# A change to a kernel

A Trainium2 kernel in Tile. Each change is traced through the code before it is run; then its result is given, and at the end why.

## The inputs

From the reference program:

~~~python
D_MODEL = 1024
BATCH = 1
SEQ = 512
DEPTH = 1
ATT_HEADS = 16
ATT_KV_HEADS = 2
ATT_HEAD_DIM = 64
WINDOW = 128
ATT_BLOCK = 128
SSD_EXPAND = 2
SSD_D_INNER = SSD_EXPAND * D_MODEL
SSD_HEAD_DIM = 64
SSD_HEADS = SSD_D_INNER // SSD_HEAD_DIM
SSD_GROUPS = 4
SSD_STATE = 128
SSD_CONV = 4
SSD_CHUNK = 128
FFN_HIDDEN = -(-8 * D_MODEL // (3 * 256)) * 256
LN_EPS = 1e-5
RMS_EPS = 1e-5
DEEPNORM_ALPHA = (2 * DEPTH) ** 0.25
DEEPNORM_BETA = (8 * DEPTH) ** -0.25
Q_DIM = ATT_HEADS * ATT_HEAD_DIM
KV_DIM = ATT_KV_HEADS * ATT_HEAD_DIM
BC_DIM = SSD_GROUPS * SSD_STATE
CONV_DIM = SSD_D_INNER + 2 * BC_DIM
IN_SIZES = (Q_DIM, KV_DIM, KV_DIM, SSD_D_INNER, SSD_D_INNER, BC_DIM, BC_DIM, SSD_HEADS, 2 * D_MODEL)
IN_DIM = sum(IN_SIZES)
kernel_name = 'hybrid_ssd_swa_sink_alibi_deepnorm'
~~~

The reference program's inputs, by name, type and shape:

~~~text
x: float32 [1, 512, 1024]
ln_in_g: float32 [1024]
ln_in_b: float32 [1024]
w_in: float32 [1, 1024, 8480]
conv_w: float32 [1, 4, 3072]
conv_b: float32 [1, 3072]
dt_bias: float32 [1, 32]
a_log: float32 [1, 32]
d_skip: float32 [1, 32]
ssd_norm_w: float32 [1, 2048]
att_sinks: float32 [1, 16]
w_ssd_out: float32 [1, 2048, 1024]
w_att_out: float32 [1, 1024, 1024]
w_mix_out: float32 [1, 1024, 1024]
ln_mix_g: float32 [1, 1024]
ln_mix_b: float32 [1, 1024]
w_ffn_gate: float32 [1, 1024, 2816]
w_ffn_up: float32 [1, 1024, 2816]
w_ffn_down: float32 [1, 2816, 1024]
ln_ffn_g: float32 [1, 1024]
ln_ffn_b: float32 [1, 1024]
~~~

## The kernel

This version passes the check below. Parts that the changes do not touch are left out, as marked.

~~~python
from contextlib import ExitStack
from functools import partial
import numpy as np
import concourse.bass as bass
import concourse.tile as tile
from concourse import mybir
from concourse.masks import make_identity
from concourse._compat import with_exitstack
F32 = mybir.dt.float32
F32R = mybir.dt.float32r
I32 = mybir.dt.int32
AF = mybir.ActivationFunctionType
ALU = mybir.AluOpType
AX = mybir.AxisListType
P = 128
S = 512
D = 1024
NT = S // P
KD = D // P
NQ = 8
NG = 4
NH = 32
NF = 22
EPS = 1e-5
ALPHA = 2.0 ** 0.25
BIG = 1e30
LAST = 7
RAW = 4
F_ATT = (2.0, 2.0, 0.5, 5.5, 1.0)
F_SSD = ((6.0, 6.0, 6.0), (6.0, 6.0, 6.0), (6.0, 6.0, 6.0), (5.0, 5.0, 5.0))
F_END = (12.0, 4.0, 8.0)
U_K, U_V, U_Q = 0, 1, 2
U_XBC = 10
U_Z = 34
U_GA = 50
U_GB = 58
U_YB = 66
U_YA = 74
U_MIX = 90
U_FG = 98
U_FU = 120
U_FD = 142
N_UNITS = 164
C_CW = 0
C_CB = 96
C_DS = 120
C_NW = 136
C_DTB = 152
C_LN = 153
N_COLS = 201
@with_exitstack
def kernel_body(
# ... lines 53 to 59 left out
    sinks: bass.AP,
    ln_in: bass.AP,
    ln_mix: bass.AP,
    ln_ffn: bass.AP,
    out: bass.AP,
):
    nc = tc.nc
    ctx.enter_context(tc.manual_schedule(engines={mybir.EngineType.PE}))
    PSUM = bass.MemoryType.PSUM
    def pool(name, bufs=1, **kw):
        return tc.tile_pool(name=name, bufs=bufs, reuse_waits="tile", **kw)
    def gap(pl, size):
        pl.tile([P, size // 4], F32, name="gap", tag=f"gap{size}")
    const = ctx.enter_context(pool("const"))
    wp = ctx.enter_context(pool("wp"))
    dram = ctx.enter_context(tc.tile_pool(name="dram", bufs=1, space=bass.MemoryType.DRAM))
    ident = const.tile([P, P], F32, name="ident")
    make_identity(nc, ident)
    tri = const.tile([P, P], F32, name="tri")
    nc.gpsimd.memset(tri, 1.0)
    nc.gpsimd.affine_select(
        out=tri, in_=tri, pattern=[[1, P]], compare_op=ALU.is_ge, fill=0.0,
        base=0, channel_multiplier=-1,
    )
    ones = const.tile([P, P], F32, name="ones")
    nc.gpsimd.memset(ones, 1.0)
    ones_r = const.tile([P, P], F32R, name="ones_r")
    nc.scalar.copy(out=ones_r, in_=ones)
    eps_t = const.tile([P, 1], F32, name="eps_t")
    nc.gpsimd.memset(eps_t, EPS)
    pc = const.tile([P, N_COLS], F32, name="pc")
    class Units:
        def __init__(self, order, ahead, slots):
            self.order, self.ahead, self.slots = order, ahead, slots
            self.raws, self.split, self.nload, self.nsplit, self.pos = {}, {}, 0, 0, 0
        def load(self, upto):
            while self.nload < min(upto, len(self.order)):
                w = wp.tile([P, D], F32, name="w_raw", tag="w_raw", bufs=RAW)
                nc.sync.dma_start(out=w, in_=wall[self.order[self.nload]])
                self.raws[self.nload] = w
                self.nload += 1
        def prepare(self, upto, eng=None, copy=None):
            while self.nsplit < min(upto, len(self.order)):
                self.load(self.nsplit + RAW)
                w = self.raws.pop(self.nsplit)
                slot = self.slots(self.nsplit, self.order[self.nsplit])
                if len(slot) == 2:
                    hi, lo = slot
                else:
                    pl, tag, bufs = slot
                    hi = pl.tile([P, D], F32R, name="w_hi", tag=tag + "h", bufs=bufs)
                    lo = pl.tile([P, D], F32R, name="w_lo", tag=tag + "l", bufs=bufs)
                (copy or nc.scalar.copy)(out=hi, in_=w)
                self.last = (eng or nc.vector).tensor_sub(out=lo, in0=w, in1=hi.bitcast(F32))
                self.split[self.nsplit] = (hi, lo)
                self.nsplit += 1
        def next(self, unit, kt=KD, ahead=None):
            assert self.order[self.pos] == unit, (self.pos, self.order[self.pos], unit)
            self.prepare(self.pos + (self.ahead if ahead is None else ahead))
            self.pos += 1
            return tuple(a.rearrange("p (k n) -> p k n", k=kt) for a in self.split.pop(self.pos - 1))
    def mm3(ps, lhs, rhs, start, stop):
        (lh, ll), (rh, rl) = lhs, rhs
        nc.tensor.matmul(ps, lh, rh, start=start, stop=False)
        nc.tensor.matmul(ps, lh, rl, start=False, stop=False)
        nc.tensor.matmul(ps, ll, rh, start=False, stop=stop)
    class Filler:
        def __init__(self):
            self.q, self.done, self.owed = [], set(), 0.0
        def add(self, name, gen):
            self.q.append((name, gen))
        def step(self):
            while self.q:
                name, gen = self.q[0]
                try:
                    next(gen)
                    return True
                except StopIteration:
                    self.q.pop(0)
                    self.done.add(name)
            return False
        def fill(self, us):
            self.owed += us / 0.65
            while self.owed >= 1.0 and self.step():
                self.owed -= 1.0
            self.owed = min(self.owed, 1.0)
        def need(self, name):
            while name not in self.done:
                if not self.step():
                    assert name in self.done, name
                self.owed -= 1.0
    def ln_stats(pl, src, between=None, cuts=(0, 512, 1024)):
        n = len(cuts) - 1
        st = pl.tile([P, 4, 6], F32, name="ln_st", tag="ln_st", bufs=2)[:, 0:n]
        for i in range(n):
            nc.vector.bn_stats(out=st[:, i], in_=src[:, cuts[i]:cuts[i + 1]])
            if i == 0 and between:
                between()
        mv = pl.tile([P, 2], F32, name="ln_mv", tag="ln_mv", bufs=3)
        nc.vector.bn_aggr(out=mv, in_=st)
        rs = pl.tile([P, 1], F32, name="ln_rs", tag="ln_rs", bufs=3)
        nc.scalar.activation(rs, mv[:, 1:2], AF.Sqrt, bias=eps_t, scale=1.0)
        return mv[:, 0:1], rs
    def normalize(src, mean, rs):
        nc.vector.tensor_scalar(
            out=src, in0=src, scalar1=mean, scalar2=rs, op0=ALU.subtract, op1=ALU.mult)
    def affine(src, dst, gb):
        first = nc.gpsimd.tensor_mul(dst, src, gb[:, 0])
        nc.gpsimd.tensor_add(dst, dst, gb[:, 1])
        return first
    def load_gb(gb, ap, eng=nc.sync):
        eng.dma_start(out=gb, in_=ap.unsqueeze(0).broadcast_to([P, 2, D]))
    def transposed_k(pp, f, srcs, k, ln, hi, lo, lo_eng, on_act=False, between=None):
        n = len(srcs) * P
        ps = pp.tile([P, n], F32, name="ps_tr", tag="ax")
        for i, t in enumerate(srcs):
            nc.tensor.transpose(ps[:, i * P:(i + 1) * P], t[:, k * P:(k + 1) * P], ident)
            if between:
                between(i)
        g = pc[:, C_LN + 16 * ln + k:C_LN + 16 * ln + k + 1]
        b = pc[:, C_LN + 16 * ln + 8 + k:C_LN + 16 * ln + 8 + k + 1]
        nc.scalar.activation(hi, ps, AF.Identity, bias=b, scale=g)
        if on_act:
            nc.scalar.activation(f, ps, AF.Identity, bias=b, scale=g)
        else:
            nc.vector.tensor_scalar(out=f, in0=ps, scalar1=g, scalar2=b, op0=ALU.mult, op1=ALU.add)
        return lo_eng.tensor_sub(out=lo, in0=f, in1=hi.bitcast(F32))
    def split_to(hi, lo, src):
        nc.scalar.copy(out=hi, in_=src)
        return nc.vector.tensor_sub(out=lo, in0=src, in1=hi.bitcast(F32))
    h_d = dram.tile([S, D], F32, name="h_d")
    a_d = dram.tile([P, P], F32, name="a_d")
    e_d = dram.tile([P, P], F32, name="e_d")
    def xbc(g):
        return [U_XBC + 16 + g, U_XBC + 20 + g] + [U_XBC + 4 * g + t for t in range(4)]
    x0 = xbc(0)
    order = [U_K, U_V, U_Q, U_Q + 1, U_Q + 2]
    for t in range(3, NQ):
        order += [x0.pop(0), U_Q + t]
    order += x0
    order += [U_GB + f for f in range(KD)]
    order += [U_YB + f for f in range(KD)]
    for g in range(NG):
        if g + 1 < NG:
            order += xbc(g + 1)
        order += [U_Z + 4 * g + t for t in range(4)]
# ... lines 206 to 208 left out
    units = Units(
        order, 3, lambda i, u: (kv_w[:, 2 * i], kv_w[:, 2 * i + 1]) if i < 2 else (wp, "w_", 3))
    p1 = ctx.enter_context(ExitStack())
    ph1 = p1.enter_context(pool("ph1"))
    psA = p1.enter_context(tc.tile_pool(name="psA", bufs=3, space=PSUM, reuse_waits="tile"))
    psX = p1.enter_context(tc.tile_pool(name="psX", bufs=5, space=PSUM, reuse_waits="tile"))
    hT_hi = ph1.tile([P, KD, S], F32R, name="hT_hi")
    hT_lo = ph1.tile([P, KD, S], F32R, name="hT_lo")
    filler = Filler()
    fill, need = filler.fill, filler.need
    def axt(shape, name):
        return psX.tile(shape, F32, name=name, tag="ax")
    def acc_tile(name):
        return psA.tile([P, S], F32, name=name, tag="mm")
    def product(unit, a_hi, a_lo, evac):
        ps = acc_tile("ps_mm")
        hi, lo = units.next(unit)
        for k in range(KD):
            mm3(ps, (hi[:, k], lo[:, k]), (a_hi[:, k], a_lo[:, k]), k == 0, k == KD - 1)
            if k == KD - 1:
                evac(ps)
            yield
    def cols(t):
        return t.rearrange("p (g j c t) -> p g j c t", g=NG, j=2, c=NT)
    dtv = const.tile([P, P], F32, name="dtv")
    dec = const.tile([P, P], F32, name="dec")
    cdec = const.tile([P, P], F32, name="cdec")
    nac = const.tile([P, P], F32, name="nac")
    gap(const, 32)
    def dt_chain(dtr, ps):
        nc.scalar.activation(dtr, ps[0:NH], AF.Identity, bias=pc[0:NH, C_DTB:C_DTB + 1], scale=1.0)
        nc.vector.tensor_add(dtr, dtr, ps[NH:2 * NH])
        yield
        w = ph1.tile([P, 9 * P], F32, name="dt_w", tag="tB")
        xd, ee, ss, s2, pl, dA, acT, eT, ea = (w[:, i * P:(i + 1) * P] for i in range(9))
        ea = ea[:, 0:NH]
        pst = axt([P, NT, NH], "ps_dtT")
        for c in range(NT):
            nc.tensor.transpose(pst[:, c], dtr[:, c * P:(c + 1) * P], ident[0:NH, 0:NH])
        xd5 = cols(xd)
        pst5 = pst.rearrange("p c (g t j) -> p g j c t", g=NG, t=4)
        for g in range(NG):
            nc.vector.tensor_copy(xd5[:, g], pst5[:, g])
        nc.vector.scalar_tensor_tensor(out=ee, in0=xd, scalar=-1.0, in1=xd, op0=ALU.mult, op1=ALU.min)
        first = nc.scalar.activation(ee, ee, AF.Exp)
        nc.vector.tensor_scalar_add(ss, ee, 2.0)
        nc.vector.reciprocal(ss, ss)
# ... lines 256 to 290 left out
    def g_xbc(g, i):
        if i < 2:
            unit_i = 16 + 4 * i + g
            dst = ph1.tile([P, S], F32, name="bc_f", tag="bc", bufs=4)
        else:
            unit_i = 4 * g + i - 2
            dst = ph1.tile([P, S], F32, name="xs_f", tag="xs", bufs=8)
        xbc_t[g, i] = dst
        def evac(ps):
            acc = ph1.tile([P, S], F32, name="cacc", tag="cacc", bufs=2) if g > 0 else dst
            cw = C_CW + 4 * unit_i
            nc.scalar.activation(
                acc, ps, AF.Identity, bias=pc[:, C_CB + unit_i:C_CB + unit_i + 1], scale=pc[:, cw + 3:cw + 4])
            for d in range(1, 4):
                nc.vector.scalar_tensor_tensor(
                    out=acc[:, d:], in0=ps[:, :S - d], scalar=pc[:, cw + 3 - d:cw + 4 - d],
                    in1=acc[:, d:], op0=ALU.mult, op1=ALU.add)
            if g > 0:
                nc.scalar.activation(dst, acc, AF.Silu)
        yield from product(U_XBC + unit_i, hT_hi, hT_lo, evac)
    at_stack = ExitStack()
    at = at_stack.enter_context(pool("att", side="right"))
    x_sb = at.tile([P, NT, D], F32, name="x_sb", tag="attT_lo")
    kv_w = at.tile([P, 4, D], F32R, name="kv_w", tag="attT_hi")
    wdt_sb = at.tile([P, KD, NH], F32, name="wdt_sb")
    wdt_r = at.tile([P, KD, P], F32R, name="wdt_r")
    wdt_hi, wdt_lo = wdt_r[:, :, 0:NH], wdt_r[:, :, NH:2 * NH]
    nc.gpsimd.memset(wdt_r[:, :, 2 * NH:].bitcast(F32), 0.0)
    kd = [at.tile([P, 2, S], F32R, name=f"kd{i}") for i in range(2)]
    v_sb = at.tile([P, NT, P], F32, name="v_sb")
    q_t = {}
    def evac_q(t, ps):
        q_t[t] = at.tile([P, 2, S], F32R, name="q_f", tag="q_f", bufs=2)
        for j in range(2):
            own, other = (slice(64 * h, 64 * h + 64) for h in (j, 1 - j))
            nc.scalar.mul(out=q_t[t][own, j], in_=ps[own], mul=0.125)
            nc.vector.scalar_tensor_tensor(
                out=q_t[t][other, j], in0=ps[own], scalar=0.125, in1=q_t[t][own, j].bitcast(F32),
                op0=ALU.mult, op1=ALU.subtract)
    def g_q(t):
        yield from product(U_Q + t, hT_hi, hT_lo, lambda ps: evac_q(t, ps))
    def g_gb(f):
        yield from product(
            U_GB + f, hT_hi, hT_lo, lambda ps: nc.scalar.copy(out=tB[:, f], in_=ps))
    def g_yb(f):
        yield from product(
            U_YB + f, attT_hi, attT_lo,
            lambda ps: nc.vector.tensor_tensor(out=tB[:, f], in0=tB[:, f], in1=ps, op=ALU.mult))
    def scores(t):
        kv, q = t // 4, q_t[t]
        bp = at.tile([P, 2, 2, P], F32, name="bp", tag="bp", bufs=2)
# ... lines 342 to 344 left out
        sc = at.tile([P, 2, NT, P], F32, name="sc", tag="sc", bufs=2)
# ... lines 346 to 351 left out
                    def keys(a):
                        return a.unsqueeze(1).broadcast_to([a.shape[0], 2, P]) if n == 0 else a
# ... lines 354 to 365 left out
        nm = at.tile([P, 2, NT], F32, name="nm", tag="nm", bufs=2)
# ... lines 367 to 370 left out
        es = at.tile([P, 2, NT], F32, name="es", tag="es", bufs=2)
# ... lines 372 to 374 left out
        sm = at.tile([P, 2, NT], F32, name="sm", tag="sm", bufs=2)
# ... lines 376 to 388 left out
    def weighted_values(t):
        kv, sc = t // 4, att_p.pop(t)
        pT = at.tile([P, 2, 7, P], F32, name="pT", tag="pT", bufs=1)
# ... lines 392 to 402 left out
        ps = axt([P, S], "ps_o")
# ... lines 404 to 421 left out
    rel_i = at.tile([P, 2, P], I32, name="rel_i")
    relm = at.tile([P, 2, P], F32, name="relm")
    beyond = at.tile([P, P], I32, name="beyond")
    def keep(a, past, fill):
        sign = 1 if past else -1
        nc.gpsimd.affine_select(
            out=a, in_=a, pattern=[[sign, P]], compare_op=ALU.is_ge, fill=fill, base=-int(past),
            channel_multiplier=-sign)
    nc.gpsimd.iota(rel_i, pattern=[[P, 2], [-1, P]], base=0, channel_multiplier=1)
    nc.gpsimd.tensor_copy(relm, rel_i)
    keep(relm[:, 0], False, 0.0)
    keep(relm[:, 1], True, 0.0)
    nc.gpsimd.tensor_add(relm[:, 1], relm[:, 1], relm[:, 0])
    keep(relm[:, 0], False, BIG)
    nc.gpsimd.memset(beyond.bitcast(F32), 1.0)
    keep(beyond.bitcast(F32), True, 0.0)
    for ti in range(NT):
        for o in range(2 if ti == 0 else 1):
            os = slice(o * 512, (o + 1) * 512) if ti == 0 else slice(0, D)
            nc.sync.dma_start(out=x_sb[:, ti, os], in_=x[ti * P:(ti + 1) * P, os])
    nc.sync.dma_start(out=wdt_sb, in_=wdt)
    nc.sync.dma_start(out=pc, in_=pcol)
    units.load(3)
    w = []
    ps_warm = acc_tile("ps_warm")[:, 0:P]
    ps = [axt([P, S], "ps_dt"), axt([P, S], "ps_k"), acc_tile("ps_v"), acc_tile("ps_q")]
    f_t = at.tile([P, 3, S], F32, name="f_t", tag="pT")
    x_t = [x_sb[:, ti] for ti in range(NT)]
    def warm_up(n):
        for _ in range(n):
            nc.tensor.transpose(ps_warm, ident, ident)
    def hT_tile(k, **kw):
        return transposed_k(psX, f_t[:, k % 3], x_t, k, 0, hT_hi[:, k], hT_lo[:, k], nc.vector, **kw)
    with tc.manual_schedule(engines={mybir.EngineType.DVE, mybir.EngineType.Activation}):
        nc.scalar.activation(at.tile([P, 1], F32, name="root"), eps_t, AF.Sqrt)
        warm_up(40)
        nmr = at.tile([P, NT + 1], F32, name="nmr")
        def row_scale(ti, mean, rs):
            nc.vector.reciprocal(rs, rs)
            nc.vector.scalar_tensor_tensor(
                out=nmr[:, ti:ti + 1], in0=mean, scalar=-1.0, in1=rs, op0=ALU.mult, op1=ALU.mult)
            nc.scalar.activation(x_t[ti], x_t[ti], AF.Identity, bias=nmr[:, ti:ti + 1], scale=rs)
        def act_stats(src):
            junk = f_t.rearrange("p a b -> p (a b)")[:, 0:D]
            mv = at.tile([P, 2], F32, name="ln_mv", tag="ln_mv", bufs=3)
            nc.scalar.activation(junk, src, AF.Identity, scale=1.0 / D, accum_out=mv[:, 0:1])
            nm = nmr[:, NT:NT + 1]
            nc.scalar.mul(out=nm, in_=mv[:, 0:1], mul=-1.0)
            nc.scalar.activation(junk, src, AF.Square, bias=nm, accum_out=mv[:, 1:2])
            rs = at.tile([P, 1], F32, name="ln_rs", tag="ln_rs", bufs=3)
            nc.scalar.activation(rs, mv[:, 1:2], AF.Sqrt, bias=eps_t, scale=1.0 / D)
            return mv[:, 0:1], rs
        row_scale(0, *ln_stats(at, x_t[0]))
        st1 = act_stats(x_t[1])
# ... lines 476 to 479 left out
        nc.vector.reciprocal(st3[1], st3[1])
        for a in (slice(0, 256), slice(256, D)):
            normalize(x_t[3][:, a], *st3)
        units.prepare(1)
        hT_tile(0, between=lambda i: warm_up(36 * (i == 0)))
        nc.scalar.copy(out=wdt_hi, in_=wdt_sb)
        nc.vector.tensor_sub(out=wdt_lo, in0=wdt_sb, in1=wdt_hi.bitcast(F32))
        units.prepare(2)
        hT_tile(1)
        units.prepare(3)
        w += [units.next(u, ahead=0) for u in (U_K, U_V, U_Q)]
        def part(k, o, a, b):
            nc.tensor.matmul(ps[o], w[o - 1][a][:, k], (hT_hi, hT_lo)[b][:, k],
                             start=k + a + b == 0, stop=k == KD - 1 and b == 1)
        def part_dt(k, b):
            nc.tensor.matmul(ps[0], wdt_r[:, k], (hT_hi, hT_lo)[b][:, k],
                             start=k + b == 0, stop=k == KD - 1 and b == 1)
        for o, a, b in ((1, 0, 0), (1, 1, 0), (2, 0, 0), (1, 0, 1), (2, 0, 1)):
            part(0, o, a, b)
        part_dt(0, 0)
        part_dt(0, 1)
        part(0, 2, 1, 0)
        for k in range(KD):
            if k > 0:
                for o in (1, 2):
                    for a in range(2):
                        part(k, o, a, 0)
                part_dt(k, 0)
                if k == 1:
                    part(0, 3, 0, 0)
                    part(0, 3, 0, 1)
                part(k, 3, 0, 0)
                part_dt(k, 1)
                for o in (1, 2):
                    part(k, o, 0, 1)
                if k == 1:
                    part(0, 3, 1, 0)
                part(k, 3, 1, 0)
                part(k, 3, 0, 1)
            if k + 2 < KD:
                dve_ins = hT_tile(k + 2)
            if k in (3, 5):
                units.prepare(4 + k // 5)
    for ti in range(NT):
        nc.gpsimd.dma_start(out=h_d[ti * P:(ti + 1) * P], in_=x_sb[:, ti])
    al_b = at.tile([P, NH], F32, name="al_b")
    snk = at.tile([P, 16], F32, name="snk")
    nsnk = at.tile([P, 16], F32, name="nsnk")
    gap(at, 320)
    nc.sync.dma_start(out=al_b, in_=a_log.unsqueeze(0).broadcast_to([P, NH]))
    nc.sync.dma_start(out=snk, in_=sinks.unsqueeze(0).broadcast_to([P, 16]))
    with tc.issue_after(dve_ins.ins):
        nc.vector.tensor_scalar_mul(nsnk, snk, -1.0)
    dtc = dt_chain(at.tile([NH, S], F32, name="dtr"), ps[0])
    next(dtc)
    def evac_k(kv):
        own = slice(64 * kv, 64 * kv + 64)
        for half in (own, slice(64 - 64 * kv, 128 - 64 * kv)):
            nc.scalar.copy(out=kd[kv][half, 0], in_=ps[1][own])
            nc.vector.tensor_sub(out=kd[kv][half, 1], in0=ps[1][own], in1=kd[kv][own, 0].bitcast(F32))
    evac_k(0)
    evac_q(0, ps[3])
    vT = at.tile([P, S], F32, name="vT", tag="pT")
    nc.scalar.copy(out=vT, in_=ps[2])
    evac_k(1)
    fill(2.6)
    psv = axt([P, NT, P], "ps_vt")
    for c in range(NT):
        nc.tensor.transpose(psv[:, c], vT[:, c * P:(c + 1) * P], ident)
    nc.vector.tensor_copy(v_sb, psv)
    fill(4.5)
    s0 = scores(0)
    next(s0)
    fill(2.5)
    next(s0)
    fill(6.0)
    tB = ph1.tile([P, KD, S], F32, name="tB", tag="tB")
    attT_hi = at.tile([P, NQ, S], F32R, name="attT_hi", tag="attT_hi")
    attT_lo = at.tile([P, NQ, S], F32R, name="attT_lo", tag="attT_lo")
    gap(at, 288)
    for t in range(NQ):
        if t + 1 < NQ:
            need(f"q{t + 1}")
            s1 = scores(t + 1)
            next(s1)
            fill(F_ATT[0])
            next(s1)
        else:
            s1 = None
            fill(F_ATT[0])
        fill(F_ATT[1])
        if t in (1, 3):
            next(dtc)
        wv = weighted_values(t)
        next(wv)
        fill(F_ATT[2])
        next(wv)
        fill(F_ATT[3])
        next(wv)
        fill(F_ATT[4])
    need("gb")
    while any(n == "gb" for n, _ in filler.q):
        filler.step()
    with tc.issue_after(last_exp[0].ins):
        for f in range(KD):
            nc.scalar.activation(tB[:, f], tB[:, f], AF.Sigmoid)
        for i in range(6):
            nc.scalar.activation(xbc_t[0, i], xbc_t[0, i], AF.Silu)
    for f in range(KD):
        filler.add("yb", g_yb(f))
    need("gb")
    while "yb" not in filler.done or any(n == "yb" for n, _ in filler.q):
        filler.step()
    at_stack.close()
    ya_stack = p1.enter_context(ExitStack())
    l2 = ya_stack.enter_context(pool("l2"))
    yacc = l2.tile([P, KD, S], F32, name="yacc")
    ssd_stack = ExitStack()
    sd = ssd_stack.enter_context(pool("ssd", side="right"))
    ar = a_d.rearrange("(g j c t) l -> g c j (t l)", g=NG, j=2, c=NT)
    er = e_d.rearrange("(g j c t) l -> g c j (t l)", g=NG, j=2, c=NT)
    dt5, dec5, cd5, nac5 = cols(dtv), cols(dec), cols(cdec), cols(nac)
    z_t, y_t, yn_t, L_t, E_t, a_t, h_t = {}, {}, {}, {}, {}, {}, {}
    def ssd_pre(i):
        g, c = divmod(i, NT)
        L = sd.tile([P, 2, 4, P], F32, name="L", tag="L", bufs=3)
        L_t[i] = L
        nc.sync.dma_start(
            out=L.rearrange("p j t l -> p j (t l)"),
            in_=ar[g, c].unsqueeze(0).broadcast_to([P, 2, 4 * P]))
        if c > 0:
            E = sd.tile([P, 4, P], F32, name="E", tag="E", bufs=2)
            E_t[i] = E
            for j in range(2):
                nc.sync.dma_start(
                    out=E[64 * j:64 * j + 64].rearrange("p t l -> p (t l)"),
                    in_=er[g, c, j].unsqueeze(0).broadcast_to([64, 4 * P]))
        Lf = L.rearrange("p j t l -> p (j t) l")
        nc.gpsimd.affine_select(
            out=Lf, in_=Lf, pattern=[[0, 8], [1, P]], compare_op=ALU.is_ge, fill=-BIG,
            base=0, channel_multiplier=-1)
        for j in range(2):
            for t in range(4):
                nc.scalar.activation(L[:, j, t], L[:, j, t], AF.Exp, bias=nac5[:, g, j, c, t:t + 1], scale=1.0)
    def ssd_a(i):
        g, c = divmod(i, NT)
        cs = slice(c * P, (c + 1) * P)
        b_f, c_f = xbc_t[g, 0], xbc_t[g, 1]
        xs = [xbc_t[g, 2 + t] for t in range(4)]
        if c == 0:
            y = sd.tile([P, 4, S], F32, name="y_g", tag="y_g", bufs=1)
# ... lines 631 to 633 left out
        L = L_t[i]
        ps = axt([P, P], "ps_cb")
        nc.tensor.matmul(ps, b_f[:, cs], c_f[:, cs], start=True, stop=True)
        cb = sd.tile([P, P], F32, name="cb", tag="cb", bufs=2)
        nc.scalar.copy(out=cb, in_=ps)
        Lf = L.rearrange("p j t l -> p (j t) l")
        nc.vector.tensor_tensor(out=Lf, in0=Lf, in1=cb.unsqueeze(1).broadcast_to([P, 8, P]), op=ALU.mult)
        ps = axt([P, 4, 2, 64], "ps_x")
        for t in range(4):
            nc.tensor.transpose(ps[:, t].rearrange("p j d -> p (j d)"), xs[t][:, cs], ident)
        X = sd.tile([P, 4, 2, 64], F32, name="X", tag="X", bufs=2)
        for j in range(2):
            nc.vector.tensor_tensor(
                out=X[:, :, j], in0=ps[:, :, j],
                in1=dt5[:, g, j, c].unsqueeze(2).broadcast_to([P, 4, 64]), op=ALU.mult)
        bt = Xd = None
        if c < NT - 1:
            ps = axt([P, P], "ps_bt")
            nc.tensor.transpose(ps, b_f[:, cs], ident)
            bt = sd.tile([P, P], F32, name="bt", tag="bt", bufs=2)
            nc.scalar.copy(out=bt, in_=ps)
            Xd = sd.tile([P, 4, 2, 64], F32, name="Xd", tag="Xd", bufs=2)
            for j in range(2):
                nc.gpsimd.tensor_tensor(
                    out=Xd[:, :, j], in0=X[:, :, j],
                    in1=dec5[:, g, j, c].unsqueeze(2).broadcast_to([P, 4, 64]), op=ALU.mult)
        a_t[i] = (X, bt, Xd)
    def ssd_b(i):
        g, c = divmod(i, NT)
        cs = slice(c * P, (c + 1) * P)
        y, c_f, L = y_t[g], xbc_t[g, 1], L_t.pop(i)
        X, bt, Xd = a_t.pop(i)
        h_prev = h_t.pop(g, None)
        if c < NT - 1:
            pss = axt([P, 4, 2, 64], "ps_st")
            nc.tensor.matmul(
                pss.rearrange("p t j d -> p (t j d)"), bt, Xd.rearrange("p t j d -> p (t j d)"),
                start=True, stop=True)
            h = sd.tile([P, 4, 2, 64], F32, name="h_st", tag="h_st", bufs=2)
            h_t[g] = h
            if c == 0:
                nc.scalar.copy(out=h, in_=pss)
            else:
                for j in range(2):
                    nc.gpsimd.tensor_tensor(
                        out=h[:, :, j], in0=h_prev[:, :, j],
                        in1=cd5[:, g, j, c].unsqueeze(2).broadcast_to([P, 4, 64]), op=ALU.mult)
                nc.vector.tensor_add(h, h, pss)
        if c > 0:
            pso = axt([P, 4, P], "ps_yo")
            for t in range(4):
                nc.tensor.matmul(
                    pso[:, t], h_prev[:, t].rearrange("p j d -> p (j d)"), c_f[:, cs], start=True, stop=True)
            yo = sd.tile([P, 4, P], F32, name="yo", tag="tmp", bufs=3)
            nc.vector.tensor_mul(yo, pso, E_t.pop(i))
            nc.gpsimd.tensor_add(y[:, :, cs], y[:, :, cs], yo)
        yield
        psd = axt([P, 4, P], "ps_yd")
        for t in range(4):
            for j in range(2):
                nc.tensor.matmul(
                    psd[64 * j:64 * j + 64, t], X[:, t, j], L[:, j, t], start=True, stop=True)
        nc.vector.tensor_add(y[:, :, cs], y[:, :, cs], psd)
        yield
    def g_z(g, t):
        def evac(ps):
            z = sd.tile([P, S], F32, name="z", tag="z", bufs=4)
            nc.scalar.activation(z, ps, AF.Silu)
            z_t[g, t] = z
        yield from product(U_Z + 4 * g + t, hT_hi, hT_lo, evac)
    def gate_norm(g):
        y = y_t[g]
        sq = sd.tile([P, S], F32, name="sq", tag="sq")
        for t in range(4):
# ... lines 708 to 710 left out
            else:
                s1 = sd.tile([P, S], F32, name="s1", tag="tmp", bufs=3)
                nc.scalar.square(out=s1, in_=y[:, t])
                nc.gpsimd.tensor_add(sq, sq, s1)
        sqr = [sd.tile([P, S], F32R, name="sqr", tag="tmp", bufs=3) for _ in range(2)]
        split_to(*sqr, sq)
        yield
        ps = axt([P, S], "ps_ms")
        for i in range(2):
            nc.tensor.matmul(ps, ones_r, sqr[i], start=i == 0, stop=i == 1)
        nc.scalar.activation(sq, ps, AF.Sqrt, bias=eps_t, scale=1.0 / 512.0)
        nc.vector.reciprocal(sq, sq)
        yield
        yh = l2.tile([P, 4, S], F32R, name="yh", tag="yh", bufs=1)
        yl = l2.tile([P, 4, S], F32R, name="yl", tag="yl", bufs=1)
        for t in range(4):
            i = 4 * g + t
            nc.vector.scalar_tensor_tensor(
                out=y[:, t], in0=y[:, t], scalar=pc[:, C_NW + i:C_NW + i + 1], in1=sq,
                op0=ALU.mult, op1=ALU.mult)
            split_to(yh[:, t], yl[:, t], y[:, t])
        yn_t[g] = (yh, yl)
        yield
    def g_ya(g, i, evac):
        ps = [acc_tile("ps_mm"), acc_tile("ps_mm")]
        hi, lo = units.next(U_YA + 4 * g + i, 4)
        yh, yl = yn_t[g]
        for u in range(2):
            us = slice(u * P, (u + 1) * P)
            if g == NG - 1 and i == u == 0:
                for a, b in ((hi, yh), (lo, yh), (hi, yl)):
                    for k in range(4):
                        nc.tensor.matmul(ps[u], a[:, k, us], b[:, k], start=a is hi and b is yh and k == 0,
                                         stop=b is yl and k == 3)
                evac(2 * i + u, ps[u])
                yield
                continue
            for k in range(4):
                mm3(ps[u], (hi[:, k, us], lo[:, k, us]), (yh[:, k], yl[:, k]), k == 0, k == 3)
                if k == 3:
                    evac(2 * i + u, ps[u])
                yield
    def evac_ya(g):
        def evac(f, ps):
            if g == 0:
                nc.scalar.copy(out=yacc[:, f], in_=ps)
            else:
                nc.vector.tensor_add(yacc[:, f], yacc[:, f], ps)
        return evac
    sga = {}
    def g_ga(f):
        def evac(ps):
            sga[f] = ph1.tile([P, S], F32, name="sga", tag="xs", bufs=8)
            nc.scalar.activation(sga[f], ps, AF.Sigmoid)
            nc.gpsimd.tensor_mul(yacc[:, f], yacc[:, f], sga[f])
            nc.gpsimd.tensor_add(yacc[:, f], yacc[:, f], tB[:, f])
        yield from product(U_GA + f, hT_hi, hT_lo, evac)
    def add_stage(g):
        if g + 1 < NG:
            for i in range(6):
                filler.add(f"x{g + 1}", g_xbc(g + 1, i))
        for t in range(4):
            filler.add(f"z{g}{t}", g_z(g, t))
        if g > 0:
            for i in range(4):
                filler.add(f"ya{g - 1}{i}", g_ya(g - 1, i, evac_ya(g - 1)))
        if g == NG - 1:
            for f in range(KD):
                filler.add(f"ga{f}", g_ga(f))
    def all_done(prefix):
        while any(str(n).startswith(prefix) for n, _ in filler.q):
            filler.step()
    ssd_pre(0)
    ssd_pre(1)
    ssd_a(0)
    fill(4.0)
    norm = iter(())
    for i in range(NG * NT):
        g, c = divmod(i, NT)
        if c == 0 and g > 0:
            norm = gate_norm(g - 1)
            next(norm)
        if c == 0:
            add_stage(g)
        f0, f1, f2 = F_SSD[g]
        if i + 2 < NG * NT:
            ssd_pre(i + 2)
        if i + 1 < NG * NT:
            if c == NT - 1:
                all_done(f"x{g + 1}")
            ssd_a(i + 1)
        fill(f0)
        b = ssd_b(i)
        next(b)
        go = c > 0 or g == NG - 1
        fill(f1)
        if go:
            next(norm, None)
        next(b)
        fill(f2)
        if go:
            next(norm, None)
        if c == NT - 1:
            all_done(f"z{g}")
            if g > 0:
                all_done(f"ya{g - 1}")
    norm = gate_norm(NG - 1)
    next(norm)
    fill(F_END[0])
    next(norm)
    fill(F_END[1])
    next(norm)
    fill(F_END[2])
    gap(sd, 480)
    ssd_stack.close()
    r3s = ExitStack()
    r3 = r3s.enter_context(pool("r3", side="right"))
    mT_hi = r3.tile([P, KD, S], F32R, name="mT_hi")
    mT_lo = r3.tile([P, KD, S], F32R, name="mT_lo")
    def evac_mix(f, ps):
        s = sga.pop(f)
        nc.vector.tensor_mul(s, s, ps)
        nc.vector.tensor_add(s, s, yacc[:, f])
        last_lo[0] = split_to(mT_hi[:, f], mT_lo[:, f], s)
    last_lo = [None]
    all_done("ga")
    for i in range(4):
        filler.add("e", g_ya(3, i, evac_mix))
    all_done("e")
    p1.close()
    order = [U_MIX + k for k in range(KD)] + [U_MIX, U_FG, U_FU, U_FG + 1, U_FU + 1]
    for f in range(2, NF):
        order += [U_FG + f, U_FU + f, U_FD + f - 2]
    order += [U_FD + NF - 2, U_FD, U_FD + NF - 1] + [U_FD + f for f in range(1, NF)]
    ph2 = ctx.enter_context(pool("ph2"))
    units = Units(
        order, 3,
        lambda i, u: (ph2, "wf_", 4) if 4 <= i < 8 or U_FG <= u < U_FD or 0 < len(order) - i - 3 <= 4
        else (wp, "w_", 3))
    h2 = ph2.tile([P, NT, D], F32, name="h2")
    h2T_hi = ph2.tile([P, KD, S], F32R, name="h2T_hi")
    h2T_lo = ph2.tile([P, KD, S], F32R, name="h2T_lo")
    psn = ctx.enter_context(ExitStack())
    psX = psn.enter_context(tc.tile_pool(name="psN", bufs=2, space=PSUM, side="right"))
    psm = ctx.enter_context(ExitStack())
    ps0 = psm.enter_context(tc.tile_pool(name="psM0", bufs=3, space=PSUM, reuse_waits="tile"))
    ps1 = psm.enter_context(tc.tile_pool(name="psM1", bufs=3, space=PSUM, reuse_waits="tile"))
    gb1 = ph2.tile([P, 2, D], F32, name="gb1", tag="ln_gb")
    load_gb(gb1, ln_in, nc.scalar)
    res = []
    for ti in range(NT):
        hr = r3.tile([P, D], F32, name="h_r", tag="h_r", bufs=4)
        nc.scalar.dma_start(out=hr, in_=h_d[ti * P:(ti + 1) * P])
        first = affine(hr, hr, gb1)
        if ti == 0:
            tc.add_manual_dep(
                first.ins, last_lo[0].ins.name,
                mybir.DependencyInfo(mybir.DependencyClass.Sync, mybir.DependencyReason.DATA), reason="ports")
        res.append(hr)
    gb2 = ph2.tile([P, 2, D], F32, name="gb2", tag="ln_gb")
    load_gb(gb2, ln_mix, nc.gpsimd)
    def h2T_tile(half, k, **kw):
        cs = slice(256 * half, 256 * half + 256)
        return transposed_k(
            psX, r3.tile([P, 256], F32, name="ln_f", tag="ln_f", bufs=3), [res[2 * half], res[2 * half + 1]], k, 1,
            h2T_hi[:, k, cs], h2T_lo[:, k, cs], nc.gpsimd, **kw)
    mix_w = []
    for half in range(2):
        toks = (2 * half, 2 * half + 1)
        acc = {}
        for ti in toks:
            acc[ti] = [pp.tile([P, S], F32, name="ps_mix", tag="mm")
                       for pp in ((ps1, ps1), (ps0, ps0), (ps1, ps0), (ps1, ps1))[ti]]
        for step in range(KD):
            if half == 0:
                mix_w.append(units.next(U_MIX + step, 2, ahead=min(3, KD - step)))
            elif step == KD - 1:
                mix_w[0] = units.next(U_MIX, 2, ahead=0)
            k = (4, 5, 6, 7, 1, 2, 3, 0)[step] if half else step
            hi, lo = mix_w[k]
            for ti in toks:
                ts = slice(ti * P, (ti + 1) * P)
                for o in range(2):
                    mm3(acc[ti][o], (mT_hi[:, k, ts], mT_lo[:, k, ts]), (hi[:, o], lo[:, o]),
                        step == 0, step == KD - 1)
            if half == 1:
                if step >= 4:
                    units.prepare(KD + 2 * step - 6)
                if 3 <= step < 7:
                    h2T_tile(0, 2 * (step - 3))
                    h2T_tile(0, 2 * (step - 3) + 1)
        for ti in toks:
            hr = res[ti]
            for o in range(2):
                os = slice(o * 512, (o + 1) * 512)
                nc.vector.scalar_tensor_tensor(
                    out=hr[:, os], in0=hr[:, os], scalar=ALPHA, in1=acc[ti][o], op0=ALU.mult, op1=ALU.add)
            mean, rs = ln_stats(r3, hr)
            nc.vector.reciprocal(rs, rs)
            normalize(hr, mean, rs)
    psm.close()
    psF = ctx.enter_context(tc.tile_pool(name="psF", bufs=4, space=PSUM, reuse_waits="tile"))
    def ff_product(ps, w, cs, between=None):
        hi, lo = w
        for k in range(KD):
            mm3(ps[:, cs], (hi[:, k], lo[:, k]), (h2T_hi[:, k, cs], h2T_lo[:, k, cs]), k == 0, k == KD - 1)
            if between:
                between(k)
    h2T_next = iter(range(KD))
    def second_half(k):
        nonlocal h2T_last
        if k % 2:
            h2T_last = h2T_tile(1, next(h2T_next))
    h2T_last = None
    first = []
    for i, u in enumerate((U_FG, U_FU, U_FG + 1, U_FU + 1)):
        first.append((psF.tile([P, S], F32, name="ps_ff", tag="mm"), units.next(u, ahead=4 - i)))
    for i, (ps, w) in enumerate(first):
        ff_product(ps, w, slice(0, 256), second_half if i > 1 else None)
    for ps, w in first:
        ff_product(ps, w, slice(256, 512))
    with tc.issue_after(h2T_last.ins):
        for ti in range(NT):
            affine(res[ti], h2[:, ti], gb2)
    psn.close()
    gap(r3, 96)
    r3s.close()
    psD = ctx.enter_context(tc.tile_pool(name="psD", bufs=4, space=PSUM, reuse_waits="tile"))
    r4 = ctx.enter_context(pool("r4", side="right"))
    hB_hi = r4.tile([P, NF, S // 2], F32R, name="hB_hi")
    hB_lo = r4.tile([P, NF, S // 2], F32R, name="hB_lo")
    gb3 = ph2.tile([P, 2, D], F32, name="gb3", tag="ln_gb")
    load_gb(gb3, ln_ffn)
    hA = {}
    def hidden(f, pg, pu):
        sg = r4.tile([P, S], F32, name="sgf", tag="sgf", bufs=2)
        nc.scalar.activation(sg, pg, AF.Silu)
        nc.vector.tensor_mul(sg, sg, pu)
        hA_hi = r4.tile([P, S // 2], F32R, name="hA_hi", tag="hA_hi", bufs=3)
        hA_lo = r4.tile([P, S // 2], F32R, name="hA_lo", tag="hA_lo", bufs=3)
        split_to(hA_hi, hA_lo, sg[:, 0:256])
        split_to(hB_hi[:, f], hB_lo[:, f], sg[:, 256:512])
        hA[f] = (hA_hi, hA_lo)
    def down(ps, hl, f, o, wd, end=NF):
        hi, lo = wd
        mm3(ps, hl, (hi[:, o], lo[:, o]), f == 0, f == end - 1)
    def cut(hl, i):
        return tuple(a[:, i * P:(i + 1) * P] for a in hl)
    def residual(ti, y, os, acc):
        nc.vector.scalar_tensor_tensor(
            out=y[:, os], in0=h2[:, ti, os], scalar=ALPHA, in1=acc, op0=ALU.mult, op1=ALU.add)
    def final(ti, acc=None, y=None, cuts=(0, 512, 1024)):
        if acc:
            y = r4.tile([P, D], F32, name="y_o", tag="y_o", bufs=2)
# ... lines 965 to 975 left out
    accA = [[psD.tile([P, S], F32, name="ps_da", tag="dn") for _ in range(2)] for _ in range(2)]
    def down_a(f):
        wd = units.next(U_FD + f, 2)
        hl = hA.pop(f)
        for i in range(2):
            for o in range(2):
                down(accA[i][o], cut(hl, i), f, o, wd)
    def down_b(f):
        wd = units.next(U_FD + f, 2)
        for i in range(2):
            for o in range(2):
                down(accB[i][o], cut((hB_hi[:, f], hB_lo[:, f]), i), f, o, wd, NF - LAST if i + o == 2 else NF)
    hidden(0, first[0][0], first[1][0])
    hidden(1, first[2][0], first[3][0])
    for f in range(2, NF):
        pss = []
        for u in (U_FG, U_FU):
            ps = psF.tile([P, S], F32, name="ps_ff", tag="mm")
# ... lines 994 to 998 left out
    accB = [[psF.tile([P, S], F32, name="ps_db", tag="mm") for _ in range(2)] for _ in range(2)]
# ... lines 1000 to 1006 left out
    y3 = r4.tile([P, D], F32, name="y_o", tag="y_o", bufs=2)
# ... lines 1008 to 1014 left out
    for cs in (slice(0, 256), slice(256, 512)):
        ps = psD.tile([P, 256], F32, name="ps_end", tag="dn")
# ... lines 1017 to 1022 left out
_INS = ['x', 'wall', 'wdt', 'pcol', 'a_log', 'sinks', 'ln_in', 'ln_mix', 'ln_ffn']
_OUTS = [((512, 1024), 'float32')]
def _layout(inp):
    a = {k: np.asarray(v) for k, v in inp.items()}
    w_in = a['w_in'][0]
    def tiles(w, k):
        n = 1024 // k
        kk = w.shape[0] // P
        return w.reshape(kk // k, k, P, w.shape[1] // n, n).transpose(0, 3, 2, 1, 4).reshape(-1, P, 1024)
# ... lines 1032 to 1046 left out
    dtb = np.tile(a['dt_bias'][0], 4).reshape(P, 1)
# ... lines 1048 to 1056 left out
def kernel(**inputs):
# ... lines 1058 to 1065 left out
    for name in _INS:
        a = _np.ascontiguousarray(laid[name])
        arrays[f"in_{name}_dram"] = a
        args.append(nc.dram_tensor(f"in_{name}_dram", a.shape, _mybir.dt.from_np(a.dtype), kind="ExternalInput").ap())
    for i, (shape, dtype) in enumerate(_OUTS):
        dt = _mybir.dt.from_np(_np.dtype(dtype))
        args.append(nc.dram_tensor(f"out_{i}_dram", shape, dt, kind="ExternalOutput").ap())
# ... lines 1073 to 1078 left out
~~~

## The check

Each version is built for the chip and then run in the instruction-level simulator with its race detector on. The run must end, and the outputs must be finite and agree with the reference within bounds. A version can fail by a data race, a semaphore race, a deadlock, NaN or inf, wrong values, a read of memory that it has not written, or a refusal by the build. The simulator fills memory that was never written with NaN and refuses most reads of bytes that still belong to an earlier tile. Tile gives a tile its slot at its first write; tiles of one tag take their slots in the order in which the code first writes them, while other ready work may be reordered; a deadlock over slots is found when the kernel is built. The race detector takes semaphore waits and drains, with what follows from them, as order. Queue order serves between TensorE's matmuls and transposes, except in the row-tile case below; on another engine it does not order a compute instruction's write after an earlier compute instruction's read, whatever the distance. It also counts as data races, when nothing orders them, two engines on one PSUM bank and 32-partition quadrant, reads included; two matmuls from different row tiles of one tiling mode into one bank and quadrant; and two Pool instructions in which different Q7 cores both read or both write the same 16 partitions, the cores being counted from each operand's start partition. A wait on an engine's compute instruction covers its earlier compute instructions. Most reads of SBUF or PSUM bytes last written under another tensor's name are refused, padding included.

## Change 1, to the kernel above

~~~diff
--- before.py
+++ after.py
@@ -28,7 +28,7 @@
 RAW = 4
 F_ATT = (2.0, 2.0, 0.5, 5.5, 1.0)
 F_SSD = ((6.0, 6.0, 6.0), (6.0, 6.0, 6.0), (6.0, 6.0, 6.0), (5.0, 5.0, 5.0))
-F_END = (12.0, 4.0, 8.0)
+F_END = (7.5, 16.5)
 U_K, U_V, U_Q = 0, 1, 2
 U_XBC = 10
 U_Z = 34
@@ -164,11 +164,10 @@
         nc.vector.tensor_scalar(
             out=src, in0=src, scalar1=mean, scalar2=rs, op0=ALU.subtract, op1=ALU.mult)
     def affine(src, dst, gb):
-        first = nc.gpsimd.tensor_mul(dst, src, gb[:, 0])
+        nc.gpsimd.tensor_mul(dst, src, gb[:, 0])
         nc.gpsimd.tensor_add(dst, dst, gb[:, 1])
-        return first
-    def load_gb(gb, ap, eng=nc.sync):
-        eng.dma_start(out=gb, in_=ap.unsqueeze(0).broadcast_to([P, 2, D]))
+    def load_gb(gb, ap):
+        nc.sync.dma_start(out=gb, in_=ap.unsqueeze(0).broadcast_to([P, 2, D]))
     def transposed_k(pp, f, srcs, k, ln, hi, lo, lo_eng, on_act=False, between=None):
         n = len(srcs) * P
         ps = pp.tile([P, n], F32, name="ps_tr", tag="ax")
@@ -186,7 +185,8 @@
         return lo_eng.tensor_sub(out=lo, in0=f, in1=hi.bitcast(F32))
     def split_to(hi, lo, src):
         nc.scalar.copy(out=hi, in_=src)
-        return nc.vector.tensor_sub(out=lo, in0=src, in1=hi.bitcast(F32))
+        nc.vector.tensor_sub(out=lo, in0=src, in1=hi.bitcast(F32))
+    x_d = dram.tile([S, D], F32, name="x_d")
     h_d = dram.tile([S, D], F32, name="h_d")
     a_d = dram.tile([P, P], F32, name="a_d")
     e_d = dram.tile([P, P], F32, name="e_d")
@@ -496,6 +496,7 @@
                              start=k + b == 0, stop=k == KD - 1 and b == 1)
         for o, a, b in ((1, 0, 0), (1, 1, 0), (2, 0, 0), (1, 0, 1), (2, 0, 1)):
             part(0, o, a, b)
+            warm_up(3 * (b == 0))
         part_dt(0, 0)
         part_dt(0, 1)
         part(0, 2, 1, 0)
@@ -521,7 +522,7 @@
             if k in (3, 5):
                 units.prepare(4 + k // 5)
     for ti in range(NT):
-        nc.gpsimd.dma_start(out=h_d[ti * P:(ti + 1) * P], in_=x_sb[:, ti])
+        nc.gpsimd.dma_start(out=x_d[ti * P:(ti + 1) * P], in_=x_sb[:, ti])
     al_b = at.tile([P, NH], F32, name="al_b")
     snk = at.tile([P, 16], F32, name="snk")
     nsnk = at.tile([P, 16], F32, name="nsnk")
@@ -577,6 +578,16 @@
         fill(F_ATT[3])
         next(wv)
         fill(F_ATT[4])
+    gb1 = [at.tile([P, D], F32, name="gb1", tag="q_f", bufs=2) for _ in range(2)]
+    for i, t in enumerate(gb1):
+        nc.gpsimd.dma_start(out=t, in_=ln_in[i:i + 1].broadcast_to([P, D]))
+    for ti in range(NT):
+        row = at.tile([P, D], F32, name="row", tag="sc", bufs=2)
+        rows = slice(ti * P, (ti + 1) * P)
+        nc.gpsimd.dma_start(out=row, in_=x_d[rows])
+        nc.gpsimd.tensor_mul(row, row, gb1[0])
+        nc.gpsimd.tensor_add(row, row, gb1[1])
+        nc.gpsimd.dma_start(out=h_d[rows], in_=row)
     need("gb")
     while any(n == "gb" for n, _ in filler.q):
         filler.step()
@@ -723,13 +734,15 @@
         yield
         yh = l2.tile([P, 4, S], F32R, name="yh", tag="yh", bufs=1)
         yl = l2.tile([P, 4, S], F32R, name="yl", tag="yl", bufs=1)
+        yn_t[g] = (yh, yl)
         for t in range(4):
             i = 4 * g + t
             nc.vector.scalar_tensor_tensor(
                 out=y[:, t], in0=y[:, t], scalar=pc[:, C_NW + i:C_NW + i + 1], in1=sq,
                 op0=ALU.mult, op1=ALU.mult)
             split_to(yh[:, t], yl[:, t], y[:, t])
-        yn_t[g] = (yh, yl)
+            if t == 1:
+                yield
         yield
     def g_ya(g, i, evac):
         ps = [acc_tile("ps_mm"), acc_tile("ps_mm")]
@@ -738,10 +751,11 @@
         for u in range(2):
             us = slice(u * P, (u + 1) * P)
             if g == NG - 1 and i == u == 0:
-                for a, b in ((hi, yh), (lo, yh), (hi, yl)):
-                    for k in range(4):
-                        nc.tensor.matmul(ps[u], a[:, k, us], b[:, k], start=a is hi and b is yh and k == 0,
-                                         stop=b is yl and k == 3)
+                for k in range(4):
+                    nc.tensor.matmul(ps[u], hi[:, k, us], yh[:, k], start=k == 0, stop=False)
+                    nc.tensor.matmul(ps[u], lo[:, k, us], yh[:, k], start=False, stop=False)
+                for k in range(4):
+                    nc.tensor.matmul(ps[u], hi[:, k, us], yl[:, k], start=False, stop=k == 3)
                 evac(2 * i + u, ps[u])
                 yield
                 continue
@@ -802,13 +816,13 @@
         fill(f0)
         b = ssd_b(i)
         next(b)
-        go = c > 0 or g == NG - 1
+        slots = (0, 1, 2, 3) if g == NG - 1 else (2, 4, 5, 6)
         fill(f1)
-        if go:
+        if 2 * c in slots:
             next(norm, None)
         next(b)
         fill(f2)
-        if go:
+        if 2 * c + 1 in slots:
             next(norm, None)
         if c == NT - 1:
             all_done(f"z{g}")
@@ -818,9 +832,9 @@
     next(norm)
     fill(F_END[0])
     next(norm)
+    next(norm)
+    next(norm)
     fill(F_END[1])
-    next(norm)
-    fill(F_END[2])
     gap(sd, 480)
     ssd_stack.close()
     r3s = ExitStack()
@@ -831,8 +845,7 @@
         s = sga.pop(f)
         nc.vector.tensor_mul(s, s, ps)
         nc.vector.tensor_add(s, s, yacc[:, f])
-        last_lo[0] = split_to(mT_hi[:, f], mT_lo[:, f], s)
-    last_lo = [None]
+        split_to(mT_hi[:, f], mT_lo[:, f], s)
     all_done("ga")
     for i in range(4):
         filler.add("e", g_ya(3, i, evac_mix))
@@ -855,20 +868,13 @@
     psm = ctx.enter_context(ExitStack())
     ps0 = psm.enter_context(tc.tile_pool(name="psM0", bufs=3, space=PSUM, reuse_waits="tile"))
     ps1 = psm.enter_context(tc.tile_pool(name="psM1", bufs=3, space=PSUM, reuse_waits="tile"))
-    gb1 = ph2.tile([P, 2, D], F32, name="gb1", tag="ln_gb")
-    load_gb(gb1, ln_in, nc.scalar)
     res = []
     for ti in range(NT):
         hr = r3.tile([P, D], F32, name="h_r", tag="h_r", bufs=4)
         nc.scalar.dma_start(out=hr, in_=h_d[ti * P:(ti + 1) * P])
-        first = affine(hr, hr, gb1)
-        if ti == 0:
-            tc.add_manual_dep(
-                first.ins, last_lo[0].ins.name,
-                mybir.DependencyInfo(mybir.DependencyClass.Sync, mybir.DependencyReason.DATA), reason="ports")
         res.append(hr)
     gb2 = ph2.tile([P, 2, D], F32, name="gb2", tag="ln_gb")
-    load_gb(gb2, ln_mix, nc.gpsimd)
+    load_gb(gb2, ln_mix)
     def h2T_tile(half, k, **kw):
         cs = slice(256 * half, 256 * half + 256)
         return transposed_k(
~~~

### Trace

1. The hunks, in order.
 - `F_END` goes from three fills to two, same sum 24.
 - `affine`, `split_to` lose their return values; `load_gb` always uses `nc.sync`.
 - New DRAM tile `x_d` [512, 1024].
 - `warm_up(3 * (b == 0))` among the first `part` calls: PSUM tile `ps_warm`, tag "mm".
 - The raw normalized rows go to `x_d` instead of `h_d`.
 - New block in the attention pool: two `gb1` tiles on tag "q_f", four `row` tiles on tag "sc", DMAs and Pool arithmetic, result to `h_d`.
 - `gate_norm`: `yn_t[g]` is set before the loop, and a yield is added after `t == 1`.
 - `g_ya`: order of the first product of the last group.
 - SSD loop: `slots` replaces `go`; the tail has four `next(norm)`.
 - `last_lo`, old `gb1`, the manual dependency and the late affine are removed; `gb2` is loaded from sync.

2. Warm-up matmuls. Tuples are `(o, a, b)`, so b is 0 for the first three and 3 transposes follow each; later trips add 0. They write `ps_warm`, one bank of tag "mm" with bufs=3, beside `ps_v` and `ps_q`: three tiles, three slots. Could a transpose clear the open sums of `ps[1]`? The Trainium skill's PSUM page limits the clearing to the bank written, and `ps[1]` is a "ax" tile in another bank. `ident` is full 128x128, so there is one row tile. This closes.

3. New attention block. `gb1` is 1024*4 = 4096 bytes, and `q_f` is 2*512*4 = 4096. `row` is 4096, and `sc` is 2*4*128*4 = 4096. No slot grows. Each `row` has its DMA write before `tensor_mul`, `gb1` is written by DMA before use, and `x_d` was written from `x_sb` in full, rows 0-511. Slot reuse: `row` 2 takes a slot of tag "sc" only once the tile that held it is released; for an earlier `row` the last reader is the DMA to `h_d`, a wait Tile generates. The old `q_f` and `sc` tiles have all their readers earlier in the code. Pool touches SBUF only. `h_d` is written here and read later by `hr`, a tracked DRAM tile. Nothing circular appears.

4. Removed block. The late `hr` now holds finished rows from `h_d`. The manual dependency was named "ports" and ordered Pool against Vector on disjoint tiles, so no data relied on it. `gb2` is now first on "ln_gb" in `ph2`; `gb3` follows after the affine readers. `last_lo`, `first` from `affine` have no remaining printed reader.

5. Last product in `g_ya`. `start` falls only on the first of 12 matmuls, `stop` on the last, and all pairs hi*yh, lo*yh, hi*yl occur once for k = 0..3. The sum is the same.

6. Yields of `gate_norm`. They are: (1) after `split_to(*sqr, sq)`, (2) after `reciprocal`, (3) new, after t = 1, (4) at the end. Three lines of its square loop are left out; the old tail had exactly three `next(norm)` before `g_ya(3, ...)` needed `yn_t[3]`, which leaves no room for a hidden yield there. The tail now does four, so `yh` of group 3 is complete before the "e" products.

7. The middle groups. For g = 1, `next` #1 falls at c = 0. `slots` is (2, 4, 5, 6). Slot 2 is c = 1 after `fill(f1)`: #2. Slot 4 is c = 2 after `fill(f1)`: #3, which sets `yn_t[0]` and writes `yh[:, 0:2]`, `yl[:, 0:2]`. Slot 5 is c = 2 after `fill(f2)`: #4, which writes t = 2, 3. Between #3 and #4 lies one whole `fill(f2)`. Question: can that fill emit a product of `g_ya(0, ...)`, which reads `yh[:, k]` for k up to 3?

8. Count of filler steps. `add_stage(1)` queues 6 `x2` items of 8 yields (48), 4 `z1` items of 8 (32), then `ya00`..`ya03`. Thus 80 steps precede `ya00`. The queue is empty on entry, because `all_done("z0")` drains stage 0, whose queue ends with z. Each fill adds 6/0.65 = 9.23.
 In stage 0 the queue also holds 80 steps. `fill(4.0)` on an empty queue clamps `owed` to 1.0, and 1 + 9*9.23 = 84 exceeds 80, so it runs dry and the later fills clamp `owed` to 1.0 again. Stage 1 starts with 1.0.
 Before slot 4 there are 8 fills: 1 + 73.85 = 74 steps, so `ya00` has not started. The ninth fill reaches 1 + 83.08 = 84 steps. `all_done("x2")` comes only at c = 3 and adds none before this.

9. Steps 81 to 84 are therefore `ya00`, u = 0, k = 0, 1, 2, 3. The lookup `yh, yl = yn_t[g]` succeeds, since `yn_t[g] = (yh, yl)` was moved ahead of the loop. Then `mm3(ps[u], (hi[:, k, us], lo[:, k, us]), (yh[:, k], yl[:, k]), ...)` reads `yh[:, 2]`, `yl[:, 2]`, `yh[:, 3]`, `yl[:, 3]`. Their only writer, `split_to(yh[:, t], yl[:, t], y[:, t])` for t = 2 and 3, is emitted at slot 5, afterwards. Even with `owed` starting at 0, 83 steps would reach k = 2. PE is under `manual_schedule`, and dependencies follow code order, so the later write waits for the read and never the reverse.
 The before version set `yn_t` and wrote all four t in one `next` at c = 1, step 56 or so, long before step 81.

10. What the read meets. `yh` for group 0 is the first tile of its tag in `l2`. Bytes for t = 2, 3 carry either nothing or an earlier tile's data, both of which the simulator catches as an unwritten or foreign read.

11. Group g = 3, briefly. The queue starts with 32 z steps, fills are 5/0.65 = 7.69. Slot 1 (#3) is after 3 fills, about 24 steps; slot 2 (#4) is after 5 fills, about 39 steps. Steps 33 to 39 are `ya20` products, again before t = 2, 3. The same fault occurs in g = 2 with the counts of step 8.

12. Weighing. The DMA and Pool block, warm-up and PSUM order all close. The split of `gate_norm` lets the filler read half-written `yh`/`yl`, certain on every schedule since it is fixed in code order. The first to be met is stage 1's `ya00` at k = 2. A slot deadlock or a race does not arise from it, because the write is merely ordered after the read. The forecast is a read of memory not written under that tile.

Verdict before the run: it reads memory that it has not written, or goes out of bounds (chance of passing: 5 in 100).

### Result

The version read memory that it had not written, or went out of bounds.

~~~text
RuntimeError: Attempt to read data for sbuf tensor yh_3346 (id: 374) accessed memory that's potentially conflicting with
  - attT_lo_641 (line 559, id: 81)
~~~

## Trying a fix

Steps 8, 9 and 11 found it: the tensor `yh_3346` is `yh`, read at columns t = 2, 3 before their `split_to`; `attT_lo_641` (line 559, id 81) is the attention tile whose bytes lie there. A repair must advance the fourth `next(norm)` in every stage.

~~~diff
--- before.py
+++ after.py
@@ -817,5 +817,5 @@
         b = ssd_b(i)
         next(b)
-        slots = (0, 1, 2, 3) if g == NG - 1 else (2, 4, 5, 6)
+        slots = (0, 1, 1) if g == NG - 1 else (2, 3, 4)
         fill(f1)
         if 2 * c in slots:
@@ -823,5 +823,5 @@
         next(b)
         fill(f2)
-        if 2 * c + 1 in slots:
+        for _ in range(slots.count(2 * c + 1)):
             next(norm, None)
         if c == NT - 1:
~~~

In stages 1 and 2 the fourth `next` falls after 8 fills, at most 74 steps, before step 81. In stage 3 it falls after 3 fills, at most 24 steps, before step 33. Both halves are then written ahead of any product. Each half comes no later than in the failing version, which built, so a slot deadlock is unlikely. The remaining risk is a fault in the new `h_d` path or tail that this read hid. Chance of passing: 88 in 100.

The patched version passed the check.

The run confirms that the patched version passes in the simulator; it was not run on a chip. The patch cures the fault by emission order: each half is now written earlier in the code than the matmul that reads it, so Tile makes that matmul wait for the write. It gives up the fill between the halves in stage 3, where two `next` calls share a slot. "must advance the fourth `next(norm)` in every stage" is false: stage 0 has only `iter(())`, and dropping the new `yield`, with one `next(norm)` fewer in the tail, would also close the gap.

## Why change 1 failed

The deciding rule is that Tile takes dependencies from the order in which the code issues the instructions. A lookup of `yn_t[g]` that succeeds early orders nothing. Before the change, one `next` wrote all four t, in stages 1 and 2 after 6 fills, step 56, and in stage 3 after 3 fills, step 23.

A chip would be harmed: nothing orders the later write before the matmul, so it would multiply leftover attention bytes (not run).

The trace in hindsight. Steps 7 to 9 decided it, and their counts hold. Step 11 is not exact where it gives g = 2 "the counts of step 8": `owed` carries 0.77 into stage 2, so its ninth fill ends at step 83, not 84, which still reaches k = 2. In stage 3 `owed` starts at 0.54 and 39 sits on a rounding edge; k = 2 of `ya20` is step 35 either way. Step 6 inferred the absence of a hidden yield in `gate_norm`'s left-out lines from the old three `next(norm)` calls. Step 10 left open whether the bytes were unwritten or foreign; the message settles foreign. The patched version keeps the new attention block, the warm-ups and the product order, and it passed, so those closed doubts held. It also keeps the early `yn_t[g] = (yh, yl)`, so that move alone does no harm once both halves are emitted in time.

To carry over. When a generator that fills a tile gains a yield, or its publication is moved ahead of the fill, count the interleaved filler steps between the two halves and check that no consumer's read is emitted before the write of the bytes it reads, in each stage with its own queue and fill sizes.
